# A change to a kernel

A Trainium2 kernel in Tile. Each change is traced through the code before it is run; then its result is given, and at the end why.

## The inputs

From the reference program:

~~~python
D_MODEL = 1024
BATCH = 1
SEQ = 256
DEPTH = 2
ATT_HEADS = 8
ATT_HEAD_DIM = 64
ATT_WIDTH = ATT_HEADS * ATT_HEAD_DIM
MOBA_BLOCK = 256
MOBA_TOPK = 3
MOBA_Q_CHUNK = 32
RET_HEADS = 4
RET_HEAD_DIM = 128
RET_WIDTH = RET_HEADS * RET_HEAD_DIM
RET_CHUNK = 128
ROPE_BASE = 10000.0
IN_PROJ_WIDTH = 3 * ATT_WIDTH + 4 * RET_WIDTH
D_FF = 2816
N_EXPERTS = 8
TOP_K = 2
EXPERT_D_FF = 2816
MOE_GROUP = 128
EPS = 1e-6
HEAD_DIM = 64
BLOCK_Q = 128
ROPE_THETA = 10000.0
GRID_W = 64
N_EVEN = (DEPTH + 1) // 2
N_ODD = DEPTH // 2
GMLP_GROUPS = 8
GMLP_GROUP_DIM = 64
GMLP_CHUNK = 128
GMLP_WIDTH = GMLP_GROUPS * GMLP_GROUP_DIM
DIFF_HEADS = 4
DIFF_D = 64
DIFF_V = 2 * DIFF_D
MLA_HEADS = 8
MLA_Q_RANK = 256
MLA_KV_RANK = 128
MLA_NOPE = 64
MLA_ROPE = 32
MLA_V = 64
GQA_Q_HEADS = 8
GQA_KV_HEADS = 2
GQA_GROUP = GQA_Q_HEADS // GQA_KV_HEADS
GQA_DIM = 64
EVEN_IN = 2 * GMLP_WIDTH + 2 * DIFF_HEADS * 2 * DIFF_D + DIFF_HEADS * DIFF_V
EVEN_OUT = GMLP_WIDTH + DIFF_HEADS * DIFF_V
def setup_inputs(seed=0):
    out = dict(first_inputs(seed))
    for name, value in second_inputs(seed + 1).items():
        if name != "x":
            out[name + "_2"] = value
    return out
def setup_inputs(seed=0):
    import zlib
    import numpy as np
    out = dict(_drawn_inputs(seed))
    spreads = {}
    factors = {'ret_out_g': 3.069,
     'ffn1_norm_2': 5.212,
     'ffn2_norm_2': 6.627,
     'ev_norm_2': 3.275,
     'ev_sgu_norm_2': 8.0,
     'ev_b_s_2': 7.55,
     'ev_q_norm_2': 8.0,
     'ev_k_norm_2': 8.0,
     'ev_lam_q1_2': 57.346,
     'ev_lam_k1_2': 56.753,
     'ev_lam_q2_2': 8.0,
     'ev_lam_k2_2': 5.119,
     'ev_sub_norm_2': 23.388,
     'od_norm_2': 8.0,
     'od_cq_norm_2': 8.0,
     'od_ckv_norm_2': 8.0,
     'od_mla_q_norm_2': 8.0,
     'od_mla_k_norm_2': 8.0,
     'od_gqa_q_norm_2': 8.0,
     'od_gqa_k_norm_2': 8.0}
    for name, (base, spread) in spreads.items():
        noise = np.random.default_rng([zlib.crc32(name.encode()), seed]).standard_normal(out[name].shape)
        drawn = base * np.exp(spread * noise) if base else spread * noise
        out[name] = __import__('jax').numpy.asarray(drawn.astype(out[name].dtype))
    for name, factor in factors.items():
        out[name] = (out[name] * factor).astype(out[name].dtype)
    return out
~~~

## The kernel

This version passes the check below. Parts that the changes do not touch are left out, as marked.

~~~python
import math
from contextlib import ExitStack
import numpy as np
import concourse.bass as bass
import concourse.tile as tile
from concourse import mybir
F32 = mybir.dt.float32
F32R = mybir.dt.float32r
I32 = mybir.dt.int32
U32 = mybir.dt.uint32
AF = mybir.ActivationFunctionType
ALU = mybir.AluOpType
AX = mybir.AxisListType
PSUM = bass.MemoryType.PSUM
P = 128
D = 1024
NKT = 8
DFF = 2816
NCH = DFF // 256
NFT = DFF // P
NE = 8
EPS = 1e-6
MAGIC = float(0x5F3759DF)
LAM_INIT = 0.8 - 0.6 * float(np.exp(-0.3 * 0))
class Block:
    def __init__(self, tc, a, es):
        self.tc, self.nc, self.a = tc, tc.nc, a
        nc = self.nc
        pool = lambda n, b, **k: es.enter_context(tc.tile_pool(name=n, bufs=b, **k))
        self.cp = pool("const", 1)
        self.rawp = pool("raw", 3)
        self.hip = pool("hi", 3)
        self.lop = pool("lo", 3)
        self.hp = pool("ht", 1)
        self.wk = pool("wk", 2)
        self.st = pool("st", 4)
# ... lines 37 to 42 stand in the diff
        nc.scalar.activation(self.cs, craw, AF.Silu)
        self.ones = self.const("ones", [P, P])
        self.ident = self.const("ident", [P, P])
        self.x = [self.cp.tile([P, D], F32, name=f"x{t}") for t in range(2)]
    def const(self, name, shape, src=None, pool=None):
        t = (pool or self.cp).tile(shape, F32, name=f"c_{name}")
        self.nc.scalar.dma_start(t, self.a[name] if src is None else src)
        return t
    def bcast(self, name, src, n, pool):
# ... lines 52 to 61 stand in the diff
        l = self.lop.tile([P, 2048], F32R, name="wlo", tag="wlo")[:, :n]
        nc.vector.tensor_sub(l, r, h.bitcast(F32))
        return h, l
    def split(self, h, l, src):
        self.nc.scalar.copy(h, src)
        self.nc.vector.tensor_sub(l, src, h.bitcast(F32))
    def mm3(self, out, lh, ll, rh, rl, start, stop):
        mm = self.nc.tensor.matmul
        mm(out, lh, rh, start=start, stop=False)
        mm(out, lh, rl, start=False, stop=False)
        mm(out, ll, rh, start=False, stop=stop)
    def rsqrt(self, ss, n, mean):
        nc = self.nc
        v, xh, y, d = (self.st.tile([P, n], F32, name=f"rs_{k}{n}", tag=f"rs_{k}{n}") for k in "vxyd")
        yi = self.st.tile([P, n], I32, name=f"rs_i{n}", tag=f"rs_i{n}")
        nc.vector.tensor_scalar(v, ss, 1.0 / mean, EPS, op0=ALU.mult, op1=ALU.add)
        nc.vector.tensor_scalar(yi, v.bitcast(I32), 1, None, op0=ALU.logical_shift_right)
        nc.vector.tensor_scalar(y.bitcast(I32), yi, -1.0, MAGIC, op0=ALU.mult, op1=ALU.add)
        nc.vector.tensor_scalar(xh, v, -0.5, None, op0=ALU.mult)
        for _ in range(3):
            if n == 1:
                nc.vector.scalar_tensor_tensor(d, y, xh, y, op0=ALU.mult, op1=ALU.mult)
            else:
                nc.vector.tensor_mul(d, y, y)
                nc.vector.tensor_mul(d, d, xh)
            nc.vector.scalar_tensor_tensor(y, d, 1.5, y, op0=ALU.add, op1=ALU.mult)
        return y
    def sumsq(self, src, n):
        s = self.st.tile([P, 1], F32, name="ss", tag="ss")
        junk = self.wk.tile([P, D], F32, name="junk", tag="junk", bufs=1)[:, :n]
        self.nc.scalar.activation(junk, src, AF.Square, accum_out=s)
        return s
    def group_rsqrt(self, src, groups, n):
        nc = self.nc
        sq = self.wk.tile([P, D], F32, name="junk", tag="junk", bufs=1)[:, :groups * n]
        nc.scalar.activation(sq.rearrange("p (g n) -> p g n", n=n), src, AF.Square)
        s = self.st.tile([P, groups], F32, name=f"gs{groups}", tag=f"gs{groups}")
        nc.vector.tensor_reduce(s, sq.rearrange("p (g n) -> p g n", n=n), AX.X, ALU.add)
        return self.rsqrt(s, groups, n)
    def transposed(self, src, n, out=None):
        p = self.pt.tile([P, 512], F32, name="pt", tag="pt")
        for j in range(n):
            self.nc.tensor.transpose(p[:, j * P:(j + 1) * P], src[:, j * P:(j + 1) * P], self.ident)
        return p[:, :n * P].rearrange("p (j n) -> p j n", n=P)
    def to_features(self, src, h, l, n, gain=None):
        nc = self.nc
        for g in range(0, n, 4):
            k = min(4, n - g)
            p = self.transposed(src[:, g * P:(g + k) * P], k)
            if gain is not None:
                t = self.wk.tile([P, 512], F32, name="tf", tag="tf")[:, :k * P].rearrange("p (j n) -> p j n", n=P)
                nc.vector.tensor_mul(t, p, gain[:, g:g + k].unsqueeze(2).to_broadcast([P, k, P]))
                p = t
            self.split(h[:, g:g + k], l[:, g:g + k], p)
    def features(self, t):
        return (self.hp.tile([P, NKT, P], F32R, name=f"hT{t}", tag=f"hT{t}"),
                self.hp.tile([P, NKT, P], F32R, name=f"lT{t}", tag=f"lT{t}"))
    def project(self, f, tiles, width=512, evac=None):
        for t in range(2):
            q = self.pa.tile([P, 512], F32, name="pa", tag="pa")[:, :width]
            per = NKT // len(tiles)
            for k in range(NKT):
                h, l = tiles[k // per]
                s = slice((k % per) * width, (k % per + 1) * width)
                self.mm3(q, f[t][0][:, k], f[t][1][:, k], h[:, s], l[:, s], k == 0, k == NKT - 1)
            evac(t, q)
    def out_product(self, f, src, nkt, evac, ts=(0, 1), hold=2):
        acc = {(t, c): self.pc.tile([P, 512], F32, name="acc", tag="pc") for t in ts for c in range(2)}
        n = nkt // 2
        held = []
        def part(i, t, w):
            for k in range(2):
                for c in range(2):
                    s = slice(k * D + c * 512, k * D + c * 512 + 512)
                    kt = 2 * i + k
                    self.mm3(acc[t, c], f[t][0][:, kt], f[t][1][:, kt], w[0][:, s], w[1][:, s], kt == 0, kt == nkt - 1)
        for i in range(n):
            w = self.weights(src[i])
            if i < n - hold:
                for t in ts:
                    part(i, t, w)
            else:
                held.append((i, w))
        for t in ts:
            for i, w in held:
# ... lines 147 to 159 stand in the diff
                g = self.wk.tile([P, 256], F32, name="g", tag="g")
                u = self.wk.tile([P, 256], F32, name="u", tag="u")
                if rstd is None:
                    nc.scalar.activation(g, q[:, :256], AF.Silu)
                    nc.vector.tensor_mul(u, g, q[:, 256:])
# ... lines 165 to 174 stand in the diff
    def softmax(self, s, n, kn, scale, pool, sums, mask=None):
        nc = self.nc
        e = pool.tile([P, 2, 256], F32, name="e", tag="e")[:, :n, :kn]
        m = self.st.tile([P, n], F32, name="mx", tag="mx")
        if mask is not None:
            nc.vector.scalar_tensor_tensor(e, s, scale, mask.unsqueeze(1).to_broadcast([P, n, kn]), op0=ALU.mult, op1=ALU.add)
            nc.vector.tensor_reduce(m, e, AX.X, ALU.max, negate=True)
            for j in range(n):
                nc.scalar.activation(e[:, j], e[:, j], AF.Exp, bias=m[:, j:j + 1], accum_out=sums[:, j:j + 1])
        else:
            nc.vector.tensor_reduce(m, s, AX.X, ALU.max, negate=True)
            nm = self.st.tile([P, n], F32, name="nm", tag="nm")
            nc.vector.tensor_scalar(nm, m, scale, None, op0=ALU.mult)
            for j in range(n):
                nc.scalar.activation(e[:, j], s[:, j], AF.Exp, bias=nm[:, j:j + 1], scale=scale, accum_out=sums[:, j:j + 1])
        return e
    def keys_first(self, e, n, kn, pool):
        nk = kn // P
        p = self.pt.tile([P, 512], F32, name="pt", tag="pt")
# ... lines 194 to 200 left out
    def rope(self, dst, src, tc_, ts_, heads, off, blocks, half, pool):
        nc = self.nc
        hd = off + blocks * 2 * half
        d3 = dst.rearrange("p (h d) -> p h d", h=heads)
        s3 = src.rearrange("p (h d) -> p h d", h=heads)
# ... lines 206 to 217 left out
    def gained_tables(self, cc, ss, gain, blocks, half, pool, name):
# ... lines 219 to 221 left out
        ts_ = pool.tile([P, 2, n], F32, name=f"ts_{name}")
        nc.vector.tensor_mul(tc_, cc, gain.unsqueeze(1).to_broadcast([P, 2, n]))
        for b in range(blocks):
            for i in range(2):
                a0, a1 = b * 2 * half + i * half, b * 2 * half + (1 - i) * half
# ... lines 227 to 260 stand in the diff
            self.credit -= 1
# ... lines 262 to 276 stand in the diff
            gm = gate()
            s = slice(c * 512, c * 512 + 512)
            m = self.wk.tile([P, 512], F32, name="tf", tag="tf")
            nc.vector.tensor_mul(m, p, gm[:, s])
            nc.vector.tensor_add(self.x[t][:, s], self.x[t][:, s], m)
        return evac
    def hybrid_mixer(self, l, f, gm, es):
        nc, tc, a = self.nc, self.tc, self.a
        mp = es.enter_context(tc.tile_pool(name=f"mix{l}", bufs=1))
        m2 = es.enter_context(tc.tile_pool(name=f"mixb{l}", bufs=2))
        rcc = self.const("ret_cc", [P, 2, P], pool=mp)
        rss = self.const("ret_ss", [P, 2, P], pool=mp)
        decay = self.const("decay", [P, 4, 384], pool=mp)
        mask = self.const("mask", [P, 256], pool=mp)
        gain = self.const("mix_g", [P, NKT], src=a["mix_g"][l], pool=mp)
        qT, kT, qrT, krT = (mp.tile([P, 4, 256], F32, name=f"{n}{l}") for n in ("qT", "kT", "qrT", "krT"))
        va, vr, gr = ([mp.tile([P, 512], F32, name=f"{n}{t}_{l}") for t in range(2)] for n in ("va", "vr", "gr"))
        om = [mp.tile([P, D], F32, name=f"om{t}_{l}") for t in range(2)]
        def to_T(dst):
            def evac(t, q):
                e = m2.tile([P, 512], F32, name="ev", tag="ev")
                nc.scalar.copy(e, q)
                nc.any.tensor_copy(dst[:, :, t * P:(t + 1) * P], self.transposed(e, 4))
            return evac
        def rotated(dst):
            def evac(t, q):
                e = m2.tile([P, 512], F32, name="ev", tag="ev")
                nc.scalar.copy(e, q)
                o = m2.tile([P, 512], F32, name="ro", tag="ro")
                self.rope(o, e, rcc[:, t], rss[:, t], 4, 0, 1, 64, m2)
                nc.any.tensor_copy(dst[:, :, t * P:(t + 1) * P], self.transposed(o, 4))
            return evac
        def keep(dst):
# ... lines 310 to 317 left out
        for t in range(2):
            kn = (t + 1) * P
            sums = self.st.tile([P, 8], F32, name="sums", tag="sums")
            o = self.pc.tile([P, 512], F32, name="acc", tag="pc")
            for g in range(2):
                s = [self.pc.tile([P, 512], F32, name="acc", tag="pc")[:, :2 * kn].rearrange("p (i k) -> p i k", i=2) for _ in range(2)]
# ... lines 324 to 340 left out
            nc.vector.tensor_scalar(oa, oa, r, None, op0=ALU.mult)
# ... lines 342 to 345 left out
        for h in range(4):
            p = self.pc.tile([P, 512], F32, name="acc", tag="pc")
            nc.tensor.matmul(p[:, :256], krT[:, h, :P], qrT[:, h, :], start=True, stop=True)
            nc.tensor.matmul(p[:, 256:384], krT[:, h, P:], qrT[:, h, P:], start=True, stop=True)
            s = m2.tile([P, 384], F32, name="sT", tag="sT", bufs=4)
            nc.vector.tensor_mul(s, p[:, :384], decay[:, h])
            sT.append(s)
        orr = []
        for t in range(2):
            o = self.pc.tile([P, 512], F32, name="acc", tag="pc")
            for h in range(4):
                c = slice(h * P, (h + 1) * P)
# ... lines 358 to 363 left out
            nc.scalar.copy(e, o)
# ... lines 365 to 367 left out
            orr.append(e)
        chunk(6, gate)
        mf = []
        for t in range(2):
            nc.vector.tensor_mul(om[t][:, 512:], orr[t], gr[t])
            mf.append(self.features(t))
# ... lines 374 to 415 stand in the diff
            iota = self.const("iota", [P, P], pool=mp)
            rw = self.const("router", [P, NKT, NE], pool=mp)
            hh = [mp.tile([P, D], F32R, name=f"hh{t}") for t in range(2)]
            hl = [mp.tile([P, D], F32R, name=f"hl{t}") for t in range(2)]
# ... lines 420 to 438 stand in the diff
                tile_ = lambda n, w, d=F32: mp.tile([P, w], d, name=f"{n}{t}")
                m8, i8, ix = tile_("m8", 8), tile_("i8", 8, U32), tile_("ix", 2)
                nc.vector.max(m8, lg[t])
                nc.vector.max_index(i8, m8, lg[t])
                nc.vector.tensor_copy(ix, i8[:, :2])
# ... lines 444 to 446 left out
                nc.vector.tensor_scalar(den, e2, 1.0, None, op0=ALU.add)
                nc.vector.reciprocal(den, den)
                nc.vector.tensor_mul(e2, e2, den)
                m1, m2, w = tile_("m1", 8), tile_("m2", 8), tile_("wt", 8)
                nc.vector.tensor_scalar(m1, iota[:, :NE], ix[:, 0:1], None, op0=ALU.is_equal)
                nc.vector.tensor_scalar(m2, iota[:, :NE], ix[:, 1:2], None, op0=ALU.is_equal)
                nc.vector.tensor_scalar(w, m1, den, None, op0=ALU.mult)
                nc.vector.scalar_tensor_tensor(w, m2, e2, w, op0=ALU.mult, op1=ALU.add)
                nc.vector.tensor_add(m1, m1, m2)
                mk.append(m1)
                wt.append(w)
            pos = []
            for t in range(2):
                q = self.pc.tile([P, 512], F32, name="acc", tag="pc")[:, :NE]
                if t == 1:
                    nc.tensor.matmul(q, self.ones, mk[0], start=True, stop=False)
                nc.tensor.matmul(q, tri, mk[t], start=t == 0, stop=True)
                o = mp.tile([P, NE], F32, name=f"off{t}")
                nc.vector.tensor_scalar(o, mk[t], -1000.0, 1000.0, op0=ALU.mult, op1=ALU.add)
                nc.vector.tensor_add(o, o, q)
                pos.append(o)
            q = self.pc.tile([P, 512], F32, name="acc", tag="pc")[:, :NE]
            for t in range(2):
                nc.tensor.matmul(q, self.ones, mk[t], start=t == 0, stop=t == 1)
            longest = mp.tile([P, 1], I32, name="longest")
            nc.vector.tensor_reduce(longest, q, AX.X, ALU.max)
            n_longest = nc.values_load(longest[0:1, 0:1], min_val=0, max_val=256,
                                       skip_runtime_bounds_check_because="an expert's list has no token twice, so its length is between 0 and 256")
            out = [mp.tile([P, D], F32, name=f"fo{t}") for t in range(2)]
            for t in range(2):
# ... lines 477 to 482 stand in the diff
                    o = m2.tile([P, P], F32R, name="oh", tag=f"oh{t}")
                    nc.vector.tensor_scalar(o, iota, at[t], None, op0=ALU.is_equal)
                    oh.append(o)
                p = self.pt.tile([P, 512], F32, name="pt", tag="pt")
                for t in range(2):
                    nc.tensor.transpose(p[:, t * P:(t + 1) * P], oh[t].bitcast(F32), self.ident)
# ... lines 489 to 502 stand in the diff
                yl = m2.tile([P, D], F32R, name="yl", tag="yl", bufs=1)
                def evac(t, c, p):
                    s = slice(c * 512, c * 512 + 512)
                    self.split(yh[:, s], yl[:, s], p)
                self.out_product({0: hid}, src, NFT, evac, ts=[0], hold=0)
                for t in range(2):
                    for c in range(2):
                        s = slice(c * 512, c * 512 + 512)
                        p = self.pc.tile([P, 512], F32, name="acc", tag="pc")
# ... lines 512 to 517 stand in the diff
                    for t in range(2):
                        at.append(m2.tile([P, 1], F32, name="at", tag=f"at{t}"))
                        nc.vector.tensor_scalar(at[t], pos[t][:, bass.ds(e, 1)], -float(P), None, op0=ALU.add)
                        w.append(m2.tile([P, 1], F32, name="wo", tag=f"wo{t}"))
                        nc.vector.tensor_copy(w[t], wt[t][:, bass.ds(e, 1)])
                    gu = a["moe_gu"][bass.ds(e, 1)].rearrange("a i p n -> (a i) p n")
# ... lines 524 to 539 stand in the diff
                    nc.vector.tensor_mul(out[t][:, s], out[t][:, s], self.mods[1, 5][:, s])
                    nc.vector.tensor_add(self.x[t][:, s], self.x[t][:, s], out[t][:, s])
    def final_norm(self):
        nc = self.nc
        with self.tc.tile_pool(name="fin", bufs=1) as pool:
            g = self.bcast("fin", self.a["final_norm_g"], D, pool)
            for t in range(2):
                r = self.rsqrt(self.sumsq(self.x[t], D), 1, D)
                for c in range(2):
                    s = slice(c * 512, c * 512 + 512)
                    nc.vector.scalar_tensor_tensor(self.x[t][:, s], self.x[t][:, s], r, g[:, s], op0=ALU.mult, op1=ALU.mult)
    def plain_norm(self, gain):
        f, r = [], []
        for t in range(2):
            f.append(self.features(t))
            self.to_features(self.x[t], *f[t], NKT, gain=gain)
            r.append(self.rsqrt(self.sumsq(self.x[t], D), 1, D))
        return f, r
    def gains(self, name, src, n=NKT):
        t = self.gp.tile([P, n], F32, name=f"g_{name}", tag=f"g{n}")
        self.nc.scalar.dma_start(t, src)
        return t
    def added(self, scale):
        def evac(t, c, p):
            s = slice(c * 512, c * 512 + 512)
            self.nc.vector.scalar_tensor_tensor(self.x[t][:, s], p, scale, self.x[t][:, s], op0=ALU.mult, op1=ALU.add)
        return evac
    def half_ffn(self, name, l):
# ... lines 568 to 574 stand in the diff
        r = self.group_rsqrt(src, groups, n)
        self.nc.vector.tensor_mul(d3, src.rearrange("p (g n) -> p g n", n=n), r.unsqueeze(2).to_broadcast([P, groups, n]))
    def even_mixer(self):
        nc, tc, a = self.nc, self.tc, self.a
        f, r = self.plain_norm(self.gains("ev", a["ev_norm"]))
        with ExitStack() as es:
            mp = es.enter_context(tc.tile_pool(name="ev", bufs=1))
            m2 = es.enter_context(tc.tile_pool(name="evb", bufs=2))
            gain = self.const("ev_out_g", [P, NKT], pool=mp)
            nc.vector.tensor_scalar(gain[:, 4:], gain[:, 4:], 1.0 - LAM_INIT, None, op0=ALU.mult)
            cc, ss = (self.const(f"dif_{n}", [P, 2, 64], pool=mp) for n in ("cc", "ss"))
            tabs = []
            for n in ("q", "k"):
                g = self.bcast(f"ev_{n}", a[f"ev_{n}_norm"], 64, mp)
                tabs.append(self.gained_tables(cc, ss, g, 1, 32, mp, f"ev_{n}"))
# ... lines 590 to 594 left out
            nc.vector.tensor_reduce(le, lp, AX.X, ALU.add)
# ... lines 596 to 598 left out
            nc.vector.tensor_scalar(nlam, nlam, -LAM_INIT, None, op0=ALU.add)
            sgu = self.bcast("sgu", a["ev_sgu_norm"], 512, mp)
            wsT = self.const("ev_wsT", [P, 8, P], pool=mp)
            bs = self.const("ev_bs", [P, 8], pool=mp)
            qT, kT = (mp.tile([P, 4, 256], F32, name=f"ev_{n}T") for n in "qk")
            v = [mp.tile([P, 512], F32, name=f"ev_v{t}") for t in range(2)]
            om = [mp.tile([P, D], F32, name=f"ev_om{t}") for t in range(2)]
# ... lines 606 to 620 left out
                o = self.pc.tile([P, 512], F32, name="acc", tag="pc")
                for g in range(2):
                    s = [self.pc.tile([P, 512], F32, name="acc", tag="pc").rearrange("p (i k) -> p i k", i=2) for _ in range(2)]
# ... lines 624 to 657 left out
                p = self.pc.tile([P, 512], F32, name="acc", tag="pc")
# ... lines 659 to 680 left out
    def odd_mixer(self):
        nc, tc, a = self.nc, self.tc, self.a
        f, r = self.plain_norm(self.gains("od", a["od_norm"]))
        with ExitStack() as es:
            mp = es.enter_context(tc.tile_pool(name="od", bufs=1))
            m2 = es.enter_context(tc.tile_pool(name="odb", bufs=2))
            cg = self.const("od_c_g", [P, 3], pool=mp)
            mcc, mss, acc, ass_ = (self.const(n, [P, 2, 32 if n[0] == "m" else 64], pool=mp) for n in ("mla_cc", "mla_ss", "ax_cc", "ax_ss"))
# ... lines 689 to 704 left out
            ch, cl = ([mp.tile([P, 3, P], F32R, name=f"od_c{n}{t}") for t in range(2)] for n in "hl")
            def first(t, q):
# ... lines 707 to 732 left out
                    p = self.pt.tile([P, 512], F32, name="pt", tag="pt")
# ... lines 734 to 750 left out
            for t in range(2):
                e = m2.tile([P, 768], F32, name="me", tag="me", bufs=1)
                e3 = e.rearrange("p (h d) -> p h d", d=96)
                for c in range(2):
                    q = self.pa.tile([P, 512], F32, name="pa", tag="pa")
                    s = slice(c * 512, c * 512 + 512)
                    self.mm3(q, ch[t][:, 2], cl[t][:, 2], ukv[0][:, s], ukv[1][:, s], True, True)
                    q3 = q.rearrange("p (h d) -> p h d", d=P)
                    nc.scalar.copy(e3[:, 4 * c:4 * c + 4, :64], q3[:, :, :64])
                    nc.scalar.copy(vc[t][:, c * 256:c * 256 + 256].rearrange("p (h d) -> p h d", d=64), q3[:, :, 64:])
                nc.vector.tensor_copy(e3[:, :, 64:], gv[t][:, P:].unsqueeze(1).to_broadcast([P, 8, 32]))
                heads96(e, mkT, mtab[1], t)
            self.project(f, [self.weights(a["od_w_in2"][j]) for j in range(2)], evac=second)
            for t in range(2):
                sums = self.st.tile([P, 8], F32, name="sums", tag="sums")
                o = self.pc.tile([P, 512], F32, name="acc", tag="pc")
                for g in range(4):
                    s = self.pc.tile([P, 512], F32, name="acc", tag="pc").rearrange("p (i k) -> p i k", i=2)
# ... lines 769 to 773 left out
            for t in range(2):
                sums = self.st.tile([P, 8], F32, name="sums", tag="sums")
                o = self.pc.tile([P, 512], F32, name="acc", tag="pc")
                for g in range(2):
                    s = [self.pc.tile([P, 512], F32, name="acc", tag="pc").rearrange("p (i k) -> p i k", i=2) for _ in range(2)]
                    for i in range(2):
                        for j in range(2):
                            b = slice(64 * j, 64 * j + 64)
                            nc.tensor.matmul(s[j][:, i], qT[b, 2 * g + i, t * P:(t + 1) * P], kT[b, 0, :], start=True, stop=True)
                    for j in range(2):
                        self.attend(t, s[j], 4 * j + 2 * g, 2, sums, 0.125, o, lambda h, k: gv[k][:, (h // 4) * 64:(h // 4) * 64 + 64], m2)
                self.normalized(om[t][:, 512:], o, sums)
            mf = []
            for t in range(2):
# ... lines 788 to 800 stand in the diff
        b = Block(tc, a, es)
        with ExitStack() as e1:
            b.modg = e1.enter_context(tc.tile_pool(name="modg", bufs=1))
# ... lines 804 to 809 stand in the diff
            for t in range(2):
                nc.sync.dma_start(b.x[t], a["x"][t])
            b.pump(99)
            b.first_mixer(0)
            if upto >= 1:
# ... lines 815 to 819 left out
            else:
                eab.close()
        b.gp = es.enter_context(tc.tile_pool(name="gains", bufs=2))
        steps = [b.final_norm, lambda: b.half_ffn("f1", 0), b.even_mixer, lambda: b.half_ffn("f2", 0),
                 lambda: b.half_ffn("f1", 1), b.odd_mixer, lambda: b.half_ffn("f2", 1)]
        for step in steps[:max(0, upto - 3)]:
            step()
        for t in range(2):
            nc.sync.dma_start(out[t], b.x[t])
def _rows(w, n=2):
    k, c = w.shape
    return np.ascontiguousarray(w.reshape(k // (n * P), n, P, c).transpose(0, 2, 1, 3).reshape(-1, P, n * c))
def _cols(w, width=512, per=4):
    k, c = w.shape
    w = w.reshape(k // (per * P), per, P, c // width, width)
    return np.ascontiguousarray(w.transpose(3, 0, 2, 1, 4).reshape(-1, P, per * width))
def _gate_up(g, u):
    k, f = g.shape
    return _cols(np.concatenate([g.reshape(k, f // 256, 256), u.reshape(k, f // 256, 256)], 2).reshape(k, 2 * f))
def _feat(v):
    return np.ascontiguousarray(v.reshape(-1, P).T)
def _constants():
    f = np.float32
    pos = np.arange(256, dtype=f)
# ... lines 844 to 848 left out
    def tok(v):
        return np.ascontiguousarray(v.reshape(2, P, -1).transpose(1, 0, 2).astype(f))
    c = {"ident": np.eye(P, dtype=f), "ones": np.ones((P, P), f)}
    c["tri"] = np.triu(np.ones((P, P), f), 1)
    c["iota"] = np.tile(np.arange(P, dtype=f), (P, 1))
    for name, (cc, ss) in {
        "ret": tables(pos, 64), "dif": tables(pos, 32), "mla": tables(pos, 16),
    }.items():
        c[f"{name}_cc"], c[f"{name}_ss"] = tok(cc), tok(ss)
    rc, rs = tables(pos // 64, 16)
    cc, cs = tables(pos % 64, 16)
    c["ax_cc"], c["ax_ss"] = tok(np.concatenate([rc, cc], 1)), tok(np.concatenate([rs, cs], 1))
# ... lines 861 to 867 left out
    c["decay"] = np.ascontiguousarray(dec.transpose(1, 0, 2).astype(f))
    return c
def _arrays(i):
    a = _constants()
    a["x"] = np.ascontiguousarray(i["x"].reshape(2, P, D))
# ... lines 873 to 880 stand in the diff
    a["w_in"] = np.stack([_cols(w[l]) for l in range(2)])
    a["w_out"] = np.stack([_rows(i["w_out"][l]) for l in range(2)])
    a["mix_g"] = np.stack([_feat(np.concatenate([i["att_out_g"][l], i["ret_out_g"][l]])) for l in range(2)])
    a["ffn_gu"] = _gate_up(i["ffn_w_gate"][0], i["ffn_w_up"][0])
    a["ffn_d"] = _rows(i["ffn_w_down"][0])
    a["router"] = np.ascontiguousarray(i["router_w"][0].reshape(NKT, P, NE).transpose(1, 0, 2))
    a["moe_gu"] = np.stack([_gate_up(i["moe_w_gate"][0, e], i["moe_w_up"][0, e]) for e in range(NE)])
    a["moe_d"] = np.stack([_rows(i["moe_w_down"][0, e]) for e in range(NE)])
    for n, m in (("f1", "ffn1"), ("f2", "ffn2")):
        gu, dn = i[f"{m}_w_gu_2"], i[f"{m}_w_down_2"]
        a[f"{n}_norm"] = np.stack([_feat(i[f"{m}_norm_2"][l]) for l in range(2)])
        a[f"{n}_gu"] = np.stack([_gate_up(gu[l][:, :DFF], gu[l][:, DFF:]) for l in range(2)])
        a[f"{n}_d"] = np.stack([_rows(dn[l]) for l in range(2)])
    a["ev_norm"] = _feat(i["ev_norm_2"][0])
    w = i["ev_w_in_2"][0].reshape(D, 5, 512)
    a["ev_w_in"] = _cols(w[:, [2, 3, 4, 1, 0]].reshape(D, 2560))
    a["ev_sgu_norm"] = i["ev_sgu_norm_2"].reshape(1, 512)
    a["ev_wsT"] = np.ascontiguousarray(i["ev_w_s_2"][0].transpose(2, 0, 1))
    a["ev_bs"] = np.ascontiguousarray(i["ev_b_s_2"][0].T)
    a["ev_q_norm"], a["ev_k_norm"] = i["ev_q_norm_2"], i["ev_k_norm_2"]
    a["ev_lam"] = np.concatenate([i[f"ev_lam_{n}_2"] for n in ("q1", "k1", "q2", "k2")], 1)
    a["ev_out_g"] = np.ascontiguousarray(np.concatenate([np.ones((P, 4), np.float32)] + [i["ev_sub_norm_2"].reshape(P, 1)] * 4, 1))
# ... lines 903 to 905 left out
    cq, ckv, kpe, gq, gk, gv = np.split(w, [256, 384, 416, 928, 1056], axis=1)
    a["od_w_in1"] = _cols(np.concatenate([cq, ckv, gk], 1))
    a["od_w_in2"] = _cols(gq.reshape(D, 8, 64)[:, [0, 4, 1, 5, 2, 6, 3, 7]].reshape(D, 512))
# ... lines 909 to 911 left out
    a["od_ukv"] = np.ascontiguousarray(i["od_w_ukv_2"][0])
# ... lines 913 to 932 left out
~~~

## The check

Each version is built for the chip and then run in the instruction-level simulator with its race detector on. The run must end, and the outputs must be finite and agree with the reference within bounds. A version can fail by a data race, a semaphore race, a deadlock, NaN or inf, wrong values, a read of memory that it has not written, or a refusal by the build. The simulator fills memory that was never written with NaN and refuses most reads of bytes that still belong to an earlier tile. Tile gives a tile its slot at its first write; tiles of one tag take their slots in the order in which the code first writes them, while other ready work may be reordered; a deadlock over slots is found when the kernel is built.

## Change 1, to the kernel above

~~~diff
--- before.py
+++ after.py
@@ -37,6 +37,7 @@
         self.pa = pool("pa", 2, space=PSUM)
         self.pt = pool("pt", 2, space=PSUM)
         self.pc = pool("pc", 4, space=PSUM)
+        self.rawx, self.n_raw = None, 0
         self.side, self.credit, self.rate = [], 0.0, 0.0
         craw = self.const("c", [P, NKT])
         self.cs = self.cp.tile([P, NKT], F32, name="cs")
@@ -52,10 +53,14 @@
         t = pool.tile([P, n], F32, name=f"b_{name}")
         self.nc.scalar.dma_start(t, src.partition_broadcast(P))
         return t
+    def raw(self):
+        self.n_raw += 1
+        pool = self.rawp if self.rawx is None or self.n_raw % 6 < 3 else self.rawx
+        return pool.tile([P, 2048], F32, name="raw", tag="raw")
     def weights(self, src, n=2048):
         nc = self.nc
         self.pump(self.rate)
-        r = self.rawp.tile([P, 2048], F32, name="raw", tag="raw")[:, :n]
+        r = self.raw()[:, :n]
         nc.sync.dma_start(r, src)
         h = self.hip.tile([P, 2048], F32R, name="whi", tag="whi")[:, :n]
         nc.scalar.copy(h, r)
@@ -147,13 +152,21 @@
                 part(i, t, w)
             for c in range(2):
                 evac(t, c, acc[t, c])
-    def ffn_hidden(self, f, src, ts, hid, rstd=None, between=None):
-        nc = self.nc
+    def ffn_hidden(self, f, src, ts, hid, rstd=None, lazy=False, first=()):
+        nc = self.nc
+        late = []
+        def turn(m, t, u):
+            p = self.transposed(u, 2)
+            self.split(hid[t][0][:, 2 * m:2 * m + 2], hid[t][1][:, 2 * m:2 * m + 2], p)
         for m in range(NCH):
-            w = [self.weights(src[2 * m + i]) for i in range(2)]
+            w = list(first) if m == 0 else []
+            if not lazy:
+                w += [self.weights(src[2 * m + i]) for i in range(len(w), 2)]
             for t in ts:
                 q = self.pa.tile([P, 512], F32, name="pa", tag="pa")
                 for k in range(NKT):
+                    if len(w) <= k // 4:
+                        w.append(self.weights(src[2 * m + k // 4]))
                     h, l = w[k // 4]
                     s = slice((k % 4) * 512, (k % 4 + 1) * 512)
                     self.mm3(q, f[t][0][:, k], f[t][1][:, k], h[:, s], l[:, s], k == 0, k == NKT - 1)
@@ -165,10 +178,11 @@
                 else:
                     nc.scalar.activation(g, q[:, :256], AF.Silu, scale=rstd[t])
                     nc.vector.scalar_tensor_tensor(u, q[:, 256:], rstd[t], g, op0=ALU.mult, op1=ALU.mult)
-                p = self.transposed(u, 2)
-                self.split(hid[t][0][:, 2 * m:2 * m + 2], hid[t][1][:, 2 * m:2 * m + 2], p)
-            if between is not None:
-                between(m)
+                late.append((m, t, u))
+                if len(late) > 1:
+                    turn(*late.pop(0))
+        for x in late:
+            turn(*x)
     def hidden(self, pool, t):
         return (pool.tile([P, NFT, P], F32R, name=f"AH{t}", tag=f"AH{t}"),
                 pool.tile([P, NFT, P], F32R, name=f"AL{t}", tag=f"AL{t}"))
@@ -227,34 +241,43 @@
                 nc.vector.tensor_mul(ts_[:, :, a0:a0 + half], ss[:, :, a0:a0 + half],
                                      gain[:, a1:a1 + half].unsqueeze(1).to_broadcast([P, 2, half]))
         return tc_, ts_
-    def modulation(self, l, i, out, pool, scale_gain=None):
+    def mod(self, l, i):
         nc = self.nc
         state = {}
         def step(j):
             if j == 0:
-                state["acc"] = pool.tile([P, D], F32, name="ada", tag="ada", bufs=2)
-                nc.gpsimd.memset(state["acc"], 0.0)
-                nc.scalar.dma_start(state["acc"][0:1, :], self.a["ada_b"][l, i:i + 1, :])
+                state["acc"] = self.modp.tile([P, D], F32, name="ada", tag="ada", bufs=2)
+                if i in (2, 5):
+                    nc.gpsimd.memset(state["acc"], 0.0)
+                    nc.scalar.dma_start(state["acc"][0:1, :], self.a["ada_b"][l, i:i + 1, :])
             acc = state["acc"]
-            r = self.rawp.tile([P, 2048], F32, name="raw", tag="raw")
+            r = self.raw()
             nc.sync.dma_start(r, self.a["ada_w"][l, i, j])
             for k in range(2):
                 kt = 2 * j + k
+                if kt == 0 and i not in (2, 5):
+                    nc.vector.tensor_scalar(acc, r[:, :D], self.cs[:, :1], None, op0=ALU.mult)
+                    continue
                 nc.vector.scalar_tensor_tensor(acc, r[:, k * D:(k + 1) * D], self.cs[:, kt:kt + 1], acc, op0=ALU.mult, op1=ALU.add)
             if j < 3:
                 return
-            o = out()
-            if scale_gain is not None:
-                nc.scalar.dma_start(o, scale_gain.partition_broadcast(P))
-            for c in range(2):
-                s = slice(c * 512, c * 512 + 512)
-                p = self.pt.tile([P, 512], F32, name="pt", tag="pt")
-                nc.tensor.matmul(p, self.ones, acc[:, s], start=True, stop=True)
-                if scale_gain is not None:
-                    nc.vector.scalar_tensor_tensor(o[:, s], p, 1.0, o[:, s], op0=ALU.add, op1=ALU.mult)
-                else:
+            if i in (2, 5):
+                o = self.modg.tile([P, D], F32, name=f"mod{l}_{i}", tag="mg", bufs=2)
+                for c in range(2):
+                    s = slice(c * 512, c * 512 + 512)
+                    p = self.pt.tile([P, 512], F32, name="pt", tag="pt")
+                    nc.tensor.matmul(p, self.ones, acc[:, s], start=True, stop=True)
                     nc.scalar.copy(o[:, s], p)
-        return [lambda j=j: step(j) for j in range(4)]
+            else:
+                o = self.modg.tile([P, NKT], F32, name=f"mod{l}_{i}")
+                p = self.pt.tile([P, 512], F32, name="pt", tag="pt")[:, :NKT]
+                for k in range(NKT):
+                    nc.tensor.matmul(p[:, k:k + 1], acc[:, k * P:(k + 1) * P], self.ones[:, :1], start=True, stop=True)
+                nc.vector.tensor_add(o, p, self.ada_bf[:, l, i])
+                if i in (1, 4):
+                    nc.vector.scalar_tensor_tensor(o, o, 1.0, self.norm_gf[:, l, i // 4], op0=ALU.add, op1=ALU.mult)
+            self.mods[l, i] = o
+        self.side += [lambda j=j: step(j) for j in range(4)]
     def pump(self, n):
         self.credit += n
         while self.credit >= 1 and self.side:
@@ -262,15 +285,34 @@
             self.side.pop(0)()
         if not self.side:
             self.credit = 0.0
-    def modulated_norm(self, t, am, bm, pool):
-        nc = self.nc
-        r = self.rsqrt(self.sumsq(self.x[t], D), 1, D)
-        h = pool.tile([P, D], F32, name="h", tag="h", bufs=2)
+    def normed(self, t, pool):
+        nc = self.nc
+        s2 = self.st.tile([P, 2], F32, name="ss2", tag="ss2")
         for c in range(2):
-            s = slice(c * 512, c * 512 + 512)
-            nc.vector.scalar_tensor_tensor(h[:, s], self.x[t][:, s], r, am[:, s], op0=ALU.mult, op1=ALU.mult)
-            nc.vector.tensor_add(h[:, s], h[:, s], bm[:, s])
+            junk = self.wk.tile([P, 512], F32, name="junk", tag="junk", bufs=1)
+            nc.scalar.activation(junk, self.x[t][:, c * 512:c * 512 + 512], AF.Square, accum_out=s2[:, c:c + 1])
+        s = self.st.tile([P, 1], F32, name="ss", tag="ss")
+        nc.vector.tensor_add(s, s2[:, 0:1], s2[:, 1:2])
+        r = self.rsqrt(s, 1, D)
+        h = pool.tile([P, D], F32, name=f"h{t}", tag=f"h{t}")
+        for c in range(2):
+            nc.scalar.activation(h[:, c * 512:c * 512 + 512], self.x[t][:, c * 512:c * 512 + 512], AF.Copy, scale=r)
         return h
+    def affine(self, p, g, am, bm):
+        v = self.wk.tile([P, 512], F32, name="tf", tag="tf").rearrange("p (j n) -> p j n", n=P)
+        for j in range(4):
+            k = 4 * g + j
+            self.nc.scalar.activation(v[:, j], p[:, j], AF.Identity, bias=bm[:, k:k + 1], scale=am[:, k:k + 1])
+        return v
+    def modulated_features(self, t, am, bm, pool):
+        nc = self.nc
+        x = self.normed(t, pool)
+        h, l = self.features(t)
+        for g in range(2):
+            v = self.affine(self.transposed(x[:, g * 512:g * 512 + 512], 4), g, am, bm)
+            nc.vector.tensor_copy(h[:, 4 * g:4 * g + 4], v)
+            nc.vector.tensor_sub(l[:, 4 * g:4 * g + 4], v, h[:, 4 * g:4 * g + 4].bitcast(F32))
+        return h, l
     def gated_residual(self, gate):
         nc = self.nc
         def evac(t, c, p):
@@ -374,42 +416,29 @@
             self.to_features(om[t], *mf[t], NKT, gain=gain)
         self.out_product(mf, a["w_out"][l], NKT, self.gated_residual(gm))
     def first_mixer(self, l):
-        nc, tc, a = self.nc, self.tc, self.a
-        f = []
+        tc, mods = self.tc, self.mods
         with tc.tile_pool(name=f"mh{l}", bufs=1) as hp:
-            for t in range(2):
-                h = self.modulated_norm(t, self.mods[l, 1], self.mods[l, 0], hp)
-                f.append(self.features(t))
-                self.to_features(h, *f[t], NKT)
-        if l == 0:
-            for i in (2, 4, 3):
-                self.mod(0, i)
+            f = [self.modulated_features(t, mods[l, 1], mods[l, 0], hp) for t in range(2)]
+        for i in (2, 4, 3) if l == 0 else (4, 3, 5):
+            self.mod(l, i)
         self.rate = 0.75
         with ExitStack() as es:
-            self.hybrid_mixer(l, f, lambda: self.mods[l, 2], es)
+            self.hybrid_mixer(l, f, lambda: mods[l, 2], es)
+        self.pump(99)
     def modulated_ffn(self):
-        tc, a = self.tc, self.a
-        while (0, 3) not in self.mods:
-            self.pump(1)
-        f = []
+        tc, a, mods = self.tc, self.a, self.mods
         with tc.tile_pool(name="fh", bufs=1) as hp:
-            for t in range(2):
-                h = self.modulated_norm(t, self.mods[0, 4], self.mods[0, 3], hp)
-                f.append(self.features(t))
-                self.to_features(h, *f[t], NKT)
-        for i in (1, 0):
-            self.mod(1, i)
-        self.mod(0, 5)
-        for i in (2, 4, 3, 5):
-            self.mod(1, i)
-        self.rate = 0.75
+            f = [self.modulated_features(t, mods[0, 4], mods[0, 3], hp) for t in range(2)]
+        for l, i in ((0, 5), (1, 1), (1, 0), (1, 2)):
+            self.mod(l, i)
+        self.rate = 0.6
         with tc.tile_pool(name="fhid", bufs=1) as pool:
             hid = [self.hidden(pool, t) for t in range(2)]
             self.ffn_hidden(f, a["ffn_gu"], range(2), hid)
-            self.out_product(hid, a["ffn_d"], NFT, self.gated_residual(lambda: self.mods[0, 5]))
+            self.out_product(hid, a["ffn_d"], NFT, self.gated_residual(lambda: mods[0, 5]))
     def moe(self, eab):
         nc, tc, a = self.nc, self.tc, self.a
-        self.pump(99)
+        am, bm = self.mods[1, 4], self.mods[1, 3]
         with ExitStack() as es:
             mp = es.enter_context(tc.tile_pool(name="moe", bufs=1))
             tri = self.const("tri", [P, P], pool=mp)
@@ -420,19 +449,17 @@
             lg = []
             with tc.tile_pool(name="eh", bufs=1) as hp:
                 for t in range(2):
-                    h = self.modulated_norm(t, self.mods[1, 4], self.mods[1, 3], hp)
+                    h = self.normed(t, hp)
                     q = self.pc.tile([P, 512], F32, name="acc", tag="pc")[:, :NE]
                     for g in range(2):
                         s = slice(g * 512, g * 512 + 512)
-                        p = self.transposed(h[:, s], 4)
-                        hT = hp.tile([P, 4, P], F32, name="hTf", tag="hTf", bufs=2)
-                        nc.scalar.copy(hT, p)
+                        v = self.affine(self.transposed(h[:, s], 4), g, am, bm)
                         for k in range(4):
-                            nc.tensor.matmul(q, hT[:, k], rw[:, 4 * g + k], start=g + k == 0, stop=g + k == 4)
-                        self.split(hh[t][:, s], hl[t][:, s], h[:, s])
+                            nc.tensor.matmul(q, v[:, k], rw[:, 4 * g + k], start=g + k == 0, stop=g + k == 4)
                     v = mp.tile([P, NE], F32, name=f"lg{t}")
                     nc.vector.tensor_copy(v, q)
                     lg.append(v)
+                    self.split(hh[t], hl[t], h)
             eab.close()
             mk, wt = [], []
             for t in range(2):
@@ -477,6 +504,7 @@
                 nc.gpsimd.memset(out[t], 0.0)
             ap = es.enter_context(tc.tile_pool(name="moeh", bufs=1))
             m2 = es.enter_context(tc.tile_pool(name="moe2", bufs=2))
+            self.rawx = es.enter_context(tc.tile_pool(name="rawx", bufs=3))
             def gather(at, par):
                 oh = []
                 for t in range(2):
@@ -489,14 +517,13 @@
                 ot = m2.tile([P, 256], F32R, name="ot", tag="ot")
                 nc.vector.tensor_copy(ot, p[:, :256])
                 f = self.features(par)
-                for part, dst, eng in ((hh, f[0], nc.scalar.copy), (hl, f[1], nc.vector.tensor_copy)):
-                    for g in range(2):
-                        p = self.pt.tile([P, 512], F32, name="pt", tag="pt")
-                        for k in range(4):
-                            s = slice((4 * g + k) * P, (4 * g + k + 1) * P)
-                            for t in range(2):
-                                nc.tensor.matmul(p[:, k * P:(k + 1) * P], part[t][:, s], oh[t], start=t == 0, stop=t == 1)
-                        eng(dst[:, 4 * g:4 * g + 4], p.rearrange("p (j n) -> p j n", n=P))
+                for g in range(2):
+                    p = self.pt.tile([P, 512], F32, name="pt", tag="pt").rearrange("p (j n) -> p j n", n=P)
+                    for k in range(4):
+                        s = slice((4 * g + k) * P, (4 * g + k + 1) * P)
+                        for i, (part, t) in enumerate(((hh, 0), (hh, 1), (hl, 0), (hl, 1))):
+                            nc.tensor.matmul(p[:, k], part[t][:, s], oh[t], start=i == 0, stop=i == 3)
+                    self.split(f[0][:, 4 * g:4 * g + 4], f[1][:, 4 * g:4 * g + 4], self.affine(p, g, am, bm))
                 return f, ot
             def down(src, hid, ot, w):
                 yh = m2.tile([P, D], F32R, name="yh", tag="yh", bufs=1)
@@ -512,6 +539,16 @@
                         nc.tensor.matmul(p, ot[:, t * P:(t + 1) * P], yh[:, s], start=True, stop=False)
                         nc.tensor.matmul(p, ot[:, t * P:(t + 1) * P], yl[:, s], start=False, stop=True)
                         nc.vector.scalar_tensor_tensor(out[t][:, s], p, w[t], out[t][:, s], op0=ALU.mult, op1=ALU.add)
+            nxt = gather([pos[t][:, 0:1] for t in range(2)], 0)
+            for e in range(NE):
+                f, ot = nxt
+                hid = self.hidden(ap, 0)
+                self.ffn_hidden([f], a["moe_gu"][e], [0], [hid])
+                if e + 1 < NE:
+                    nxt = gather([pos[t][:, e + 1:e + 2] for t in range(2)], (e + 1) % 2)
+                down(a["moe_d"][e], hid, ot, [wt[t][:, e:e + 1] for t in range(2)])
+            self.rawx = None
+            self.first = [self.weights(a["f1_gu"][0][i]) for i in range(1)]
             with tc.If(n_longest > P):
                 with tc.For_i(0, NE, 1) as e:
                     at, w = [], []
@@ -524,16 +561,8 @@
                     dn = a["moe_d"][bass.ds(e, 1)].rearrange("a i p n -> (a i) p n")
                     f, ot = gather(at, 0)
                     hid = self.hidden(ap, 0)
-                    self.ffn_hidden([f], gu, [0], [hid])
+                    self.ffn_hidden([f], gu, [0], [hid], lazy=True)
                     down(dn, hid, ot, w)
-            nxt = gather([pos[t][:, 0:1] for t in range(2)], 0)
-            for e in range(NE):
-                f, ot = nxt
-                hid = self.hidden(ap, e % 2)
-                self.ffn_hidden([f], a["moe_gu"][e], [0], [hid])
-                if e + 1 < NE:
-                    nxt = gather([pos[t][:, e + 1:e + 2] for t in range(2)], (e + 1) % 2)
-                down(a["moe_d"][e], hid, ot, [wt[t][:, e:e + 1] for t in range(2)])
             for t in range(2):
                 for c in range(2):
                     s = slice(c * 512, c * 512 + 512)
@@ -568,7 +597,8 @@
         f, r = self.plain_norm(self.gains(name, self.a[f"{name}_norm"][l]))
         with self.tc.tile_pool(name=f"hid_{name}{l}", bufs=1) as pool:
             hid = [self.hidden(pool, t) for t in range(2)]
-            self.ffn_hidden(f, self.a[f"{name}_gu"][l], range(2), hid, rstd=r)
+            self.ffn_hidden(f, self.a[f"{name}_gu"][l], range(2), hid, rstd=r, first=self.first)
+            self.first = ()
             self.out_product(hid, self.a[f"{name}_d"][l], NFT, self.added(0.5))
     def grouped_rms(self, dst, src, groups, n):
         d3 = dst.rearrange("p (g n) -> p g n", n=n)
@@ -788,13 +818,6 @@
                 mf.append(self.features(t))
                 self.to_features(om[t], *mf[t], NKT)
             self.out_product(mf, a["od_w_out"], NKT, self.added(1.0))
-    def mod(self, l, i):
-        g = {1: self.a["norm_mix_g"][l:l + 1, :], 4: self.a["norm_ffn_g"][l:l + 1, :]}.get(i)
-        def out():
-            tag = {0: "mB", 1: "mA", 2: "mg", 3: "mB", 4: "mA", 5: "mg"}[i]
-            self.mods[l, i] = (self.modg if tag == "mg" else self.modp).tile([P, D], F32, name=f"mod{l}_{i}", tag=tag, bufs=2 if tag == "mg" else 1)
-            return self.mods[l, i]
-        self.side += self.modulation(l, i, out, self.modp, g)
 def program(tc, a, out, upto=99):
     nc = tc.nc
     with ExitStack() as es:
@@ -804,6 +827,8 @@
             eab = ExitStack()
             b.modp = eab.enter_context(tc.tile_pool(name="modp", bufs=1, side="right"))
             b.mods = {}
+            b.ada_bf = b.const("ada_bf", [P, 2, 6, NKT], pool=b.modg)
+            b.norm_gf = b.const("norm_gf", [P, 2, 2, NKT], pool=b.modg)
             b.mod(0, 1)
             b.mod(0, 0)
             b.pump(5)
@@ -873,8 +898,8 @@
     a["c"] = _feat(i["c"][0])
     a["ada_w"] = np.ascontiguousarray(i["ada_w"].reshape(2, 4, 2, P, 6, D).transpose(0, 4, 1, 3, 2, 5).reshape(2, 6, 4, P, 2 * D))
     a["ada_b"] = np.ascontiguousarray(i["ada_b"].reshape(2, 6, D))
-    a["norm_mix_g"] = np.ascontiguousarray(i["norm_mix_g"])
-    a["norm_ffn_g"] = np.ascontiguousarray(i["norm_ffn_g"])
+    a["ada_bf"] = np.ascontiguousarray(i["ada_b"].reshape(2, 6, NKT, P).transpose(3, 0, 1, 2))
+    a["norm_gf"] = np.ascontiguousarray(np.stack([i["norm_mix_g"], i["norm_ffn_g"]], 1).reshape(2, 2, NKT, P).transpose(3, 0, 1, 2))
     pair = [0, 2, 1, 3, 4, 6, 5, 7]
     w = i["w_in"].reshape(2, D, 56, 64)
     w = w[:, :, pair + [8 + h for h in pair] + list(range(16, 56))].reshape(2, D, 3584)
~~~

### Trace

1. The hunks, in order.
- `__init__`, `raw()`, `weights`: tag "raw" tiles alternate between `rawp` and `rawx` by `n_raw % 6`.
- `ffn_hidden`: transposes of `u` run one step late (`late`, `turn`); `lazy` loads weights inside the k loop; `first` supplies ready weights. Tags "g", "u", "pa", "pt", "whi", "wlo".
- `mod`: i in (0,1,3,4) gives a [P, 8] feature-major vector by eight one-column matmuls into "pt"; i in (2,5) keeps [P, D] on tag "mg", bufs 2.
- `normed`, `affine`, `modulated_features`: new; tags "ss2", "junk", `h{t}`, "tf".
- `first_mixer`, `modulated_ffn`: new queue order of the mods, `pump(99)` moved.
- `moe`: router on `affine` output, `hh`/`hl` unmodulated; pool `rawx`; gather sums hi and lo in one group.
- Static expert loop moved ahead of `tc.If`; `self.first` loaded before the If; `hidden(ap, 0)` always.
- `half_ffn` takes `first`; old `mod` removed; new `ada_bf`, `norm_gf`.

2. Does each `mods[l, i]` exist when Python reads it? `program` pumps 99 before `first_mixer(0)`, so (0,1), (0,0) exist. `first_mixer(0)` queues 2, 4, 3 and ends on `self.pump(99)`, which gives (0,4), (0,3). (0,2) takes the first four steps at rate 0.75, six `weights` calls; the in-projection of 3584 columns alone has 14. `modulated_ffn` queues 16 steps at 0.6: 22 calls in `ffn_hidden` and 11 in `out_product` give 33 × 0.6 = 19.8 ≥ 16. (0,5) comes first and is read only at `evac`. `first_mixer(1)` queues 4, 3, 5 and drains them before `moe` reads `self.mods[1, 4]`. The calling lines 815 to 819 are left out.

3. Tag "mg", two slots, written in the order (0,2), (0,5), (1,2), (1,5). Does a write wait on a reader behind it? (0,5) takes the free slot. (1,2) needs (0,2) released; its last reader, layer 0's mixer residual, is already past. (1,5) needs (0,5), last read in the FFN `evac`, before `first_mixer(1)`. No cycle forms.

4. Values of the feature-major mods. `acc[p, d]` sums `cs[p, kt] * w[kt*128+p, d]`; kt 0 is a plain `tensor_scalar` over all D columns, so `acc` is written before accumulation without a memset. `matmul(p[:, k:k+1], acc[:, kP:(k+1)P], ones[:, :1])` gives the partition sum for feature k·128+m on partition m. Each is start and stop together; the Trainium skill, "PSUM — Partial Sum Buffer", says a first matmul clears the written bits of the bank and leaves data, so columns 0 to 7 all stay readable. `ada_bf[p, l, i, k]` is `ada_b[l, i, k*128+p]`, the same layout. `i // 4` is 0 for i=1 (mix gain) and 1 for i=4 (ffn gain). The result (scale + bias + 1) · gain equals the old `am`. The add has one PSUM input.

5. `normed` writes both columns of `s2` before the add. The [P, 512] "junk" tile shares a tag sized to its largest member. `activation(..., AF.Copy, scale=r)` passes a [P,1] scale; the Trainium skill, "ScalarE activation tables: per-element evaluation and per-set limits", says pointer scale and bias work the same for any table, but notes special operand handling for Copy without detail. Whether a pointer scale is refused there, the Trainium skill does not say. `affine` computes scale·x + bias per partition with k = 4g+j, matching block j of the transpose. All four j fill the 512 columns of `v`.

6. `late` on tag "u" (pool `wk`, 2 slots). With two t: u(0,0) slot A; u(0,1) slot B, then turn(0,0); u(1,0) needs A, whose reader turn(0,0) is already emitted. At m=10 the list holds (10,1), and the closing loop turns it, so `hid` blocks 20:22 are written. With `ts=[0]` the pattern is the same. At most two are live at any write.

7. Router: `start=g + k == 0` holds only at (0,0), `stop=g + k == 4` only at (1,3). Between them PE writes only "pt" banks, away from the "pc" bank of `q`. Gather: each k is a closed group of four matmuls before the next start, and columns are disjoint. Empty gathered rows now hold `bm`, finite; their columns of `ot` are zero, since no token's one-hot points there, so nothing is scattered back.

8. Order of the two passes. `out[t]` is zeroed first and both passes add into it, so the swap changes only rounding. With one `hid` slot, expert e+1's first `turn` waits for `down(e)`, emitted earlier. `features(par)`: gather(e+1) writes slot (e+1)%2, last read by `ffn_hidden(e-1)`; "ot" has two slots for two live tiles.

9. `self.first` across the If. One "whi" and one "wlo" tile of three are written before `tc.If` and read in `half_ffn("f1", 0)` after it. Inside the loop two slots remain. Does the body need three? In lazy mode with one t: k=0 loads w0, k=0..3 read it, k=4 loads w1, k=4..7 read it; each tile's readers are emitted before the next load. `down` uses `hold=0`, one tile at a time. Two slots suffice; `lazy=True` is the line that secures it. Between the If and f1, `final_norm` and `plain_norm` call no `weights`. In f1 at m=0, `range(len(w), 2)` loads `src[1]`, and `first` is `f1_gu[0][0]`, equal to `src[0]`. `self.first = ()` serves the later calls. `self.rawx = None` precedes this load, so its raw tile comes from `rawp`.

10. Space per partition during the experts, in KiB. Persistent: const about 9, raw/hi/lo 72, ht 16, wk 12 (junk 4, tf 4, g 2, u 2), st about 4, modg 8 plus small vectors, about 9. Pool moe: hh/hl 16, out 8, constants and small tiles about 2. moeh 2 × 11 = 22. moe2: oh 2, ot 2, yh/yl 8. rawx 24. The sum is about 206 KiB, near the roughly 208 KiB that the Trainium skill, "SBUF — State Buffer", gives as usable, and some tiles stand in omitted lines, so no exact byte total can be formed. The difference can: at this point the change drops AH1/AL1 (22528 bytes) and adds rawx (24576 bytes), and adds `ada_bf` 384, `norm_gf` 128, eight mod vectors at 32 and "ss2" 128, a net of 2048 + 896 = 2944 bytes. The printed lines do not show an overflow, nor how much margin stood before.

11. Weighing. No fault is certain from the printed lines: values, first writes and slot orders close in steps 2 to 9. The possible faults, ranked: a build refusal from the space in step 10 or the pointer scale on Copy in step 5; then a slot deadlock from the tiles held across the If. The riskiest new access is the read of `self.first` after the loop, closed by `lazy=True` and `hold=0`, which keep the body within two slots. The forecast is a pass.

Verdict before the run: it passes the check (chance of passing: 62 in 100).

### Result

The version deadlocked.

~~~text
DeadlockException: Deadlock detected!
Tile whi_10632 (needed by I-10547, BassTileConditionalBlock from kernel.py::552) is waiting for a slot of tag 'whi' (without tag= or offset=, a tile's tag is its name) of pool 'hi' (bufs=3); only 1 of that tag's slots is held (by whi_10543), but this control-flow block can't start until as many are free as its body uses.
If the tiles on a line above must be live at the same time, raise bufs= for their tag or give some of them another tag.
  line 954, in kernel: with tile.TileContext(nc) as tc:
~~~

## Trying a fix

The message says that the block at line 552, `with tc.If(n_longest > P):`, cannot start: of the three slots of tag "whi" in pool "hi", one is held by `whi_10543`, and the body's `whi_10632` needs a slot. Line 551, added by the change, is the holder: `self.first = [self.weights(...)]`. Its reader is `half_ffn`, behind the block. Step 9 counted two live tiles, but the block reserves its body's slots before it starts. The body makes 22 "whi" tiles in `ffn_hidden` and 11 in `out_product`, so `lazy=True` does not keep it to two. Block and release wait for each other. The early weights need a place where no block stands before their reader: directly after the If. That moves "wlo" too.

~~~diff
--- before.py
+++ after.py
@@ -549,5 +549,4 @@
                 down(a["moe_d"][e], hid, ot, [wt[t][:, e:e + 1] for t in range(2)])
             self.rawx = None
-            self.first = [self.weights(a["f1_gu"][0][i]) for i in range(1)]
             with tc.If(n_longest > P):
                 with tc.For_i(0, NE, 1) as e:
@@ -564,4 +563,5 @@
                     self.ffn_hidden([f], gu, [0], [hid], lazy=True)
                     down(dn, hid, ot, w)
+            self.first = [self.weights(a["f1_gu"][0][i]) for i in range(1)]
             for t in range(2):
                 for c in range(2):
~~~

No "whi" or "wlo" tile with a reader behind the If is then live when the block starts, so all three slots of each can come free. The load still precedes the final residual and both norms, and no other `weights` call comes between it and `half_ffn`. Space does not grow. What remains is a fault that the deadlock hid, such as the pointer scale on Copy or a wrong value; the deadlock came before any run. Chance of passing: 83 in 100.

The patched version passed the check.

The run confirms that with the load moved behind the If the version builds and agrees with the reference; the patched version was not run on a chip. The patch cures the fault: no "whi" or "wlo" tile is held across the block. It gives up loading the first f1 weights before the If, so that load cannot overlap the block. Weight pools of the body's own were another place, if space allows; step 10's sum of about 206 of 208 KiB leaves little for them while `rawx` stays open. That no other `weights` call stands between the If and `half_ffn` rests in part on lines 815 to 819, which are left out.

## Why change 1 failed

The rule that decides comes from the message: a control-flow block starts only once as many slots of a tag are free as its body uses. With one of three held, two were free and did not suffice, so the body's demand was all three. In the kernel before the change the If's body drew on the same pool, but no weight tile was live across the If.

On a chip. The build stops while the instructions are being ordered, so no program exists and nothing reaches a chip.

On a chip. The build stops while the instructions are being ordered, so no program exists and nothing reaches a chip.

The trace in hindsight. Step 9 found the place and closed it wrongly: "Two slots suffice; `lazy=True` is the line that secures it." It assumed that a block takes slots one at a time as they come free, as straight-line code does. `lazy=True` and `hold=0` lower the live count, not the demand at entry. The printed code showed the ingredients: `self.first` written before `tc.If`, read after it, and a body that draws on the same three-slot tags. Step 11 named a slot deadlock from these tiles, but ranked it behind a build refusal and took the access as closed.

Step 7 also names the wrong axis: `ot` is the transpose of `oh`, so the zeros of an empty slot are a column of `oh` and a row of `ot`; its conclusion that nothing is scattered back stands. On recount 33 × 0.6 = 19.8 in step 2 and the 2944 bytes of step 10 hold. The pointer scale on `AF.Copy` (step 5) and `rawx` with three slots stand untouched in the patched version, which passed.

To carry over. When any tile stays live across `tc.If` or `For_i`, check whether the block's body draws tiles from the same pool tag. Compare the slots free at block entry with the slots the body cycles through, not with the number live at once.
